# A change to a kernel

A Trainium2 kernel in raw Bass. Each change is traced through the code before it is run; then its result is given, and at the end why.

## The inputs

From the reference program:

~~~python
D_MODEL = 1024
BATCH = 1
SEQ = 512
DEPTH = 1
POOL_WINDOWS = (2, 4, 8, 16)
N_POOL_GROUPS = len(POOL_WINDOWS)
POOL_WIDTH = D_MODEL
POOL_GROUP = POOL_WIDTH // N_POOL_GROUPS
HEAD_DIM = 64
N_Q_HEADS = D_MODEL // HEAD_DIM
N_KV_HEADS = 2
GQA_GROUP = N_Q_HEADS // N_KV_HEADS
WINDOW = 128
BLOCK = 128
ROPE_DIM = HEAD_DIM // 4
ROPE_THETA = 500000.0
Q_WIDTH = N_Q_HEADS * HEAD_DIM
KV_WIDTH = N_KV_HEADS * HEAD_DIM
D_FF = 2816
CONV_WIDTH = 3
EPS = 1e-6
IN_WIDTH = POOL_WIDTH + Q_WIDTH + 2 * KV_WIDTH + 2 * D_MODEL
N_META = 16
GRID_W = 64
DN_HEADS = 4
DN_HEAD_DIM = 128
DN_WIDTH = DN_HEADS * DN_HEAD_DIM
DN_CHUNK = 64
CONV_W = 5
AT_Q_HEADS = 8
AT_KV_HEADS = 2
AT_HEAD_DIM = 64
AT_WIDTH = AT_Q_HEADS * AT_HEAD_DIM
AT_KV_WIDTH = AT_KV_HEADS * AT_HEAD_DIM
Q_BLOCK = 128
ROPE_THETA_2 = 10000.0
ROPE_AXIS_DIM = AT_HEAD_DIM // 2
D_FF_2 = 4 * D_MODEL
MIX_WIDTH = DN_WIDTH + AT_WIDTH
IN_COLS = 4 * DN_WIDTH + 4 * DN_HEADS + AT_WIDTH + 2 * AT_KV_WIDTH
def setup_inputs(seed=0):
    out = dict(first_inputs(seed))
    for name, value in second_inputs(seed + 1).items():
        if name != "x":
            out[name + "_2"] = value
    return out
def setup_inputs(seed=0):
    import zlib
    import numpy as np
    out = dict(_drawn_inputs(seed))
    spreads = {}
    factors = {'q_norm': 8.0,
     'k_norm': 8.0,
     'sinks': 53.69,
     'conv_b': 3.098,
     'dn_out_norm_2': 11.736,
     'q_norm_2': 24.29,
     'k_norm_2': 24.654,
     'norm_mix_pre_2': 2.869,
     'norm_mix_post_2': 4.116,
     'norm_mlp_pre_2': 15.132,
     'norm_mlp_post_2': 57.929}
    for name, (base, spread) in spreads.items():
        noise = np.random.default_rng([zlib.crc32(name.encode()), seed]).standard_normal(out[name].shape)
        drawn = base * np.exp(spread * noise) if base else spread * noise
        out[name] = __import__('jax').numpy.asarray(drawn.astype(out[name].dtype))
    for name, factor in factors.items():
        out[name] = (out[name] * factor).astype(out[name].dtype)
    return out
~~~

## The kernel

This version passes the check below. Parts that the changes do not touch are left out, as marked.

~~~python
from contextlib import ExitStack
import concourse.bass as bass
import numpy as np
from concourse import mybir
P = 128
F32 = mybir.dt.float32
F32R = mybir.dt.float32r
I32 = mybir.dt.int32
ALU = mybir.AluOpType
ACT = mybir.ActivationFunctionType
AX = mybir.AxisListType.X
T = 512
META = 16
L = META + T
HALF = L // 2
D = 1024
KT = D // P
# ... lines 18 to 20 left out
FF2 = 4 * D
FT2 = FF2 // P
NB = T // P
NLEV = 6
# ... lines 25 to 48 left out
_C = [("ident", P), ("blk64", P), ("rot2", P), ("swap", P), ("upto_f", P), ("upto_b", P),
      ("lev_f", (NLEV + 1) * P), ("lev_b", (NLEV + 1) * P),
      ("rows_f", NLEV + 1), ("rows_b", NLEV + 1)]
# ... lines 52 to 58 left out
def constants():
# ... lines 60 to 77 left out
    for n in range(NLEV + 1):
        b = 1 << n
        row, col = i[:, None] // b, i[None, :] // b
        lev.append(((row % 2 == 1) & (col == row - 1)).astype(np.float32))
    put("lev_f", np.concatenate([m.T for m in lev], 1))
    put("lev_b", np.concatenate(lev, 1))
    put("rows_f", np.stack([-((i >> n) % 2 == 0).astype(np.float32) for n in range(NLEV + 1)], 1))
    put("rows_b", np.stack([-((i >> n) % 2 == 1).astype(np.float32) for n in range(NLEV + 1)], 1))
    c1 = np.zeros((P, NC1), np.float32)
    for m in range(P):
        if m % 64 < 8:
            c1[m + 8, m] = -1.0
        elif m % 64 < 16:
            c1[m - 8, m] = 1.0
    k = np.arange(256)
    ok = (k[None, :] <= i[:, None] + P) & (i[:, None] + P - k[None, :] < P)
    c1[:, P:P + 256] = np.where(ok, 0.0, -1e30)
    for g, w in enumerate((2, 4, 8, 16)):
        c1[:, P + 256 + 16 * g:P + 272 + 16 * g] = np.minimum(np.arange(16) + 1, w)
    inv = np.float32(500000.0) ** (-np.arange(0, 16, 2, dtype=np.float32) / np.float32(16))
    c1[:, NC1 - 1] = np.where(i % 64 < 16, inv[i % 8], 0.0)
    t = np.arange(T)
    freqs = np.float32(10000.0) ** (-np.arange(16, dtype=np.float32) / np.float32(16))
    ang = np.zeros((P, L), np.float32)
    for m in range(P):
        x = (t // 64 if m % 64 < 32 else t % 64).astype(np.float32)
        ang[m, META:] = x * freqs[m % 16]
    return c, c1, np.concatenate([np.cos(ang), np.sin(ang)], 1).astype(np.float32)
def wait(eng, sem, value):
    if isinstance(value, int) and value <= 0:
        return
    eng.wait_ge(sem, value)
PE_M = ["A", "T", "P1", "XY1", "P2", "XY2", "P3", "XY3", "KV", "VN", "OS"]
DVE_M = ["D", "E", "X", "XY1", "XY2", "XY3", "KV", "O"]
# ... lines 112 to 124 stand in the diff
                f"XY{_n}": 25.5 + 9.5 * (_n - 1), f"XY{_n}v": 28.5 + 9.5 * (_n - 1)})
def in_order(meta, real, engine=""):
    work = [(100 * (st + d / 2) + DUE.get(name + engine, DUE.get(name)), st, d, name)
            for st in range(NB) for d in range(2) for name in real]
    return [(-1, d, name) for name in meta for d in range(2)] + [w[1:] for w in sorted(work, key=lambda w: w[0])]
class Steps:
    def __init__(self, eng, sem, base=0):
        self.eng, self.sem, self.base, self.n = eng, sem, base, 0
    def __call__(self, ins):
        ins.then_inc(self.sem, 1)
        self.n += 1
    def settle(self):
        self.eng.wait_ge(self.sem, self.base + self.n)
def build(nc, w_stream, w_ba, x_t, vec, cst, cst1, cst2, pos, out):
    ctx = ExitStack()
    with ctx:
        def sb(name, shape, dt=F32):
            return ctx.enter_context(nc.sbuf_tensor(name, shape, dt))
        def sem(name):
            return ctx.enter_context(nc.semaphore(name))
        ps = ctx.enter_context(nc.psum_tensor("ps", [P, 8, 512], F32))
        raw = [sb(f"raw{i}", [P, 8, P]) for i in range(2)]
        w_hi = [sb(f"w_hi{i}", [P, 8, P], F32R) for i in range(4)]
        w_lo = [sb(f"w_lo{i}", [P, 8, P], F32R) for i in range(4)]
        xT = sb("xT", [P, KT, L])
        h_hi = sb("h_hi", [P, KT, L], F32R)
# ... lines 151 to 157 left out
        arena = sb("arena", [P, AC])
# ... lines 159 to 212 left out
        DQ, DK, DV = ar(4, L), ar(4, L), ar(4, L)
# ... lines 214 to 216 left out
        G, BETA, BH, NBE, KD, EGL, GCC = (ar(5, 8) for _ in range(7))
# ... lines 218 to 230 left out
        lane = [{n: ar(4, P) for n in ("EM", "QE", "QD", "AT", "X", "Y", "P")} for _ in range(2)]
        ST = [ar(4, P) for _ in range(2)]
        head_sq = [lane[0][n].rearrange("p a b -> p (a b)") for n in ("EM", "X", "Y", "P")]
# ... lines 234 to 253 left out
        S = {n: sem(n) for n in names}
        dn_pe = [sem(f"dn_pe{i}") for i in range(2)]
        dn_v = [sem(f"dn_v{i}") for i in range(2)]
        dn_a = [sem(f"dn_a{i}") for i in range(2)]
        dn_p = [sem(f"dn_p{i}") for i in range(2)]
# ... lines 259 to 272 left out
        REAL = slice(META, L)
# ... lines 274 to 276 left out
        def _(sp):
            sp.dma_start(xT[:, 0:4, :], x_t[:, 0:4, :]).then_inc(S["x_loaded0"], 16)
            def load(i):
                for j in range(4):
                    if j >= 2:
                        sp.wait_ge(split_done[j - 2], i + 1)
                    elif not isinstance(i, int) or i > 0:
# ... lines 284 to 294 left out
                    sp.dma_start(rot1, cst1[:, 0:P]).then_inc(S["misc_loaded"], 16)
                    sp.dma_start(band[:], cst1[:, P:]).then_inc(S["misc_loaded"], 16)
                    sp.dma_start(posi, pos).then_inc(S["misc_loaded"], 16)
            N_FIRST = -(-U_AT2 // 4)
            rep(sp, N_FIRST, load)
            sp.wait_ge(S["h_ready"], 32)
            sp.dma_start(arena[:, p4 + 2 * L + 640:p4 + 4 * L + 640], cst2).then_inc(S["c2_loaded"], 16)
            sp.dma_start(wba32, w_ba).then_inc(S["ba_loaded"], 16)
            with sp.Fori(N_FIRST, N_UNITS // 4, 1) as i:
                load(i)
            for f in range(KT):
                sp.wait_ge(S["x_ready"], 24 + f + 1)
                sp.dma_start(out[:, f, :], xT[:, f, REAL]).then_inc(S["out_done"], 16)
            sp.wait_ge(S["out_done"], 16 * KT)
        @block.gpsimd
        def _(pool):
            def split(i):
                for j in range(4):
                    pool.wait_ge(raw_ready[j % 2], 16 * (2 * i + j // 2 + 1))
                    if not isinstance(i, int) or i > 0:
                        pool.wait_ge(unit_done[j], i)
                    pool.nop(nofuse=True)
                    pool.wait_ge(S["ones_ready"], 1)
                    pool.tensor_scalar(w_hi[j][:], raw[j % 2][:], 1.0, 1.0, ALU.mult, ALU.mult).then_inc(S["pool_step"], 1)
                    pool.wait_ge(S["pool_step"], 4 * i + j + 1)
                    pool.tensor_tensor(w_lo[j][:], raw[j % 2][:], w_hi[j][:], ALU.subtract).then_inc(split_done[j], 1)
            n = U_OUT2 // 4 + 1
# ... lines 322 to 330 stand in the diff
                            pool.wait_ge(dn_pe[d], pe_at(st, f"P{lev - 1}"))
                        pool.tensor_tensor(b["EM"], b["AT"], m.unsqueeze(1).to_broadcast([P, 4, P]), ALU.mult).then_inc(dn_p[d], 1)
            with pool.Fori(n, N_UNITS // 4, 1) as i:
                split(i)
        @block.scalar
        def _(act):
            step = Steps(act, S["act_step"])
            def a(o, i, f, **kw):
                return nc.scalar.activation(o, i, f, **kw)
            def square(n, f, src, cols):
                wait(act, S["sq_used"], 8 * n + f - 1)
                a(n_sq[:, f % 2, 0:cols], src, ACT.Square).then_inc(S["sq_ready"], 1)
            def inverse_root(src, tmp, dst, scale, bias, done):
                step(a(tmp, src, ACT.Ln, scale=scale, bias=bias))
                step.settle()
                a(dst, tmp, ACT.Exp, scale=-0.5).then_inc(done, 1)
            def log_set():
                act.preload_act_table_set("natural_log_exp_and_others")
            def root(n, src, w):
                if n in (1, 3):
                    act.wait_ge(S["sum_done"], (n + 1) // 2)
                else:
                    act.wait_ge(S["sq_used"], 8 * (n + 1))
                inverse_root(src, w(n_rs), w(n_ri), 1.0 / D, vcol("eps"), S["rs_ready"])
            def first(x):
                return x[:, 0:T]
            def high(n, cols):
                for f in range(KT):
                    act.wait_ge(S["hn_ready"], parts_before(n) + f + 1)
                    a(h_hi[:, f, cols], n_h[:, f % 2, 0:cols.stop - cols.start], ACT.Copy).then_inc(S["hi_ready"], 1)
# ... lines 361 to 369 left out
            a(rope_c, ab, ACT.Sin, scale=-1.0, bias=vcol("half_pi")).then_inc(S["rope_ready"], 1)
            for f in range(8):
                product(act, U_POOLIN + f)
                a(U[:, f, REAL], ps[:, f % 2, :], ACT.Copy).then_inc(S["tile_read"], 1)
            def qk_in(t, n, u, gain):
# ... lines 375 to 380 left out
                a(qgb[:, t % 2, :], ps[:, n % 2, :], ACT.Copy, scale=gain).then_inc(S["tile_read"], 1)
# ... lines 382 to 387 left out
            a(vT, ps[:, 1, :], ACT.Copy).then_inc(S["tile_read"], 1)
            qk_root(0)
            for t in range(1, 9):
                qk_in(t, 9 + t, U_Q + t - 1, vcol("q_norm"))
                if t == 1:
                    act.wait_ge(S["kb_done"], 1)
                    a(KB, ps[:, 6, :], ACT.Copy).then_inc(S["kb_ready"], 1)
                    act.wait_ge(S["v_turned"], 1)
                    a(vtok.rearrange("p a b -> p (a b)"), ps[:, 7, :], ACT.Copy).then_inc(S["v_ready"], 1)
# ... lines 397 to 399 left out
            def pooled_out(k):
                product(act, U_PM + k)
                for j in range(4):
                    a(U[:, 4 * k + j, REAL], ps[:, 2 + j, :], ACT.Copy, scale=vcol("pool_scale", 4 * k + j)).then_inc(S["pm_read"], 1)
            def gate(i):
# ... lines 405 to 409 left out
                if i < 8:
                    a(GA[:, i, :], ps[:, i % 2, :], ACT.Tanh, scale=0.5, bias=vcol("b_gate", 8 + i)).then_inc(S["tile_read"], 1)
                else:
                    wait(act, S["gp_done"], i - 9)
                    a(tg[:, i % 2, :], ps[:, i % 2, :], ACT.Tanh, scale=0.5, bias=vcol("b_gate", i - 8)).then_inc(S["tile_read"], 1)
# ... lines 415 to 425 left out
            def turned(n):
                act.wait_ge(S["pT_ready"], n + 1)
                wait(act, S["pv_done"], n)
                if n >= 4:
                    a(pT[:, 0, :], ps[:, 4, :], ACT.Copy)
                a(pT[:, 1, :], ps[:, 5, :], ACT.Copy).then_inc(S["pT_copied"], 1)
# ... lines 432 to 445 left out
            def up(i):
                for h in range(2):
                    j = 2 * i + h
                    for e, dst in ((0, cg), (1, cv)):
# ... lines 450 to 455 left out
                        a(dst[:, h, :], ps[:, q, :], ACT.Identity, scale=V[:, ds(j + VOFF["conv_w"] + 2 * 2 * FT + e * FT)],
# ... lines 457 to 460 left out
            def m_high(src, n0, cnt):
                def body(i):
                    for j in range(4):
# ... lines 464 to 468 left out
                        a(g_hi[:, j, :], src[:, ds(k), :].rearrange("p a b -> p (a b)"), ACT.Copy).then_inc(S["ms_hi"], 1)
# ... lines 470 to 476 left out
            for j in range(2):
                act.wait_ge(unit_done[(us + j) % 4], ring_before(us, j, 5))
                a(g_hi[:, j, :], M1[:, 20 + j, :], ACT.Copy).then_inc(S["ms_hi"], 1)
# ... lines 480 to 487 left out
            a(wba_hi[:, :, 0:16], wba32, ACT.Copy).then_inc(S["ba_split"], 1)
# ... lines 489 to 492 left out
            def k2_in(t, n, u, gain):
# ... lines 494 to 499 left out
                a(flat(val2[t % 2]), two(n), ACT.Copy, scale=gain).then_inc(S["t2_read"], 1)
# ... lines 501 to 506 left out
            a(flat(x5[:, 1, 0:L]), two(1), ACT.Copy).then_inc(S["t2_read"], 1)
# ... lines 508 to 510 left out
            a(flat(AKB), ps[:, 4:6, 0:HALF], ACT.Copy).then_inc(S["kb2_ready"], 1)
            act.wait_ge(S["v2_turned"], 1)
            a(avtok[:, 0:4, :].rearrange("p a b -> p (a b)"), ps[:, 6, :], ACT.Copy)
            a(avtok[:, 4, :], ps[:, 7, 0:P], ACT.Copy).then_inc(S["v2_ready"], 1)
# ... lines 515 to 519 left out
            a(bat.rearrange("p (a b) -> p a b", a=2), ps[0:16, 0:2, 0:HALF], ACT.Copy).then_inc(S["bat_ready"], 1)
# ... lines 521 to 523 left out
            a(tb[0], ps[:, 7, 0:80].rearrange("p (a b) -> p a b", b=16)[:, :, 0:8], ACT.Tanh, scale=0.5)
            log_set()
            a(tb[2], tb[2], ACT.Exp, scale=-1.0)
            a(small2[:, 8:16], V[:, VOFF["a_log"]:VOFF["a_log"] + 8], ACT.Exp).then_inc(S["tab_ready"], 1)
            act.wait_ge(S["ba_ready"], 2)
            a(NBE, tb[3], ACT.Ln).then_inc(S["tab_ready"], 1)
# ... lines 530 to 533 left out
            a(EGL, gl, ACT.Exp)
            a(tb[1], gc, ACT.Exp)
            a(KD, KD, ACT.Exp).then_inc(S["tab_ready"], 1)
# ... lines 537 to 540 left out
            def turned2(n):
                act.wait_ge(S["pT2_ready"], n + 1)
                wait(act, S["o2_done"], n)
                a(ppT[:, 0:4, :].rearrange("p a b -> p (a b)"), ps[:, 6, :], ACT.Copy)
                a(ppT[:, 4, :], ps[:, 7, 0:P], ACT.Copy).then_inc(S["pT2_copied"], 1)
            def dn_copy(d):
                product(act, U_DN2 + d)
                if d >= 12:
                    a(DZ[:, d - 12, 0:HALF - META], two(d)[:, 0, META:HALF], ACT.Copy)
                    a(DZ[:, d - 12, HALF - META:T], two(d)[:, 1, :], ACT.Copy).then_inc(S["t2_read"], 1)
                    return
                wait(act, S["dn_c"], d - 1)
                a(flat(x5[:, d % 2, 2:L + 2]), two(d), ACT.Copy).then_inc(S["t2_read"], 1)
                wait(act, S["dn_c"], d)
                act.wait_ge(S["t2_read"], 6 + d + 1)
                a(y5, x5[:, d % 2, 2:L + 2], ACT.Copy, scale=vcol("dconv", 24 + d)).then_inc(S["c_act"], 1)
            def dn_tanh(d):
                wait(act, S["dn_c"], d)
                act.wait_ge(S["dn_dve"], d + 1)
                a(e5, y5, ACT.Tanh, scale=0.5).then_inc(S["c_act"], 1)
# ... lines 561 to 568 left out
            for n in range(32):
# ... lines 570 to 579 left out
                elif d < 12:
# ... lines 581 to 583 left out
            dn_root(7)
            product(act, U_DN2 + 15)
            act.wait_ge(S["o2_read"], 16)
            for f in range(4):
                a(h_hi[:, 4 + f, REAL], AQ[:, f, :], ACT.Copy).then_inc(S["att_hi"], 1)
            if True:
                if True:
                    for st, d, name in in_order(ACT_M, ACT_R, "a"):
                        b, L0, L2 = lane[d], 4 * d, 4 * d + 2
                        r = slice(0, META if st < 0 else P)
                        w = META if st < 0 else P
                        if name == "E" and d == 0 and st >= 0:
                            act.wait_ge(S["t2_read"], 22)
                            wait(act, S["z_done"], st)
                            a(tz, DZ[:, st, :], ACT.Tanh, scale=0.5).then_inc(S["z_tanh"], 1)
                        if name == "E":
                            act.wait_ge(dn_v[d], dve_at(st, "D"))
                            if st >= 0:
                                a(b["QE"], ps[:, L0, :].rearrange("p (a b) -> p a b", b=P), ACT.Exp)
                            a(b["EM"][r, :, 0:w], b["EM"][r, :, 0:w], ACT.Exp).then_inc(dn_a[d], 1)
                        elif name[0] == "P":
                            act.wait_ge(dn_pe[d], pe_at(st, name))
                            if st < 0:
                                a(b["P"][r, :, 0:w], ps[r, L0, 0:4 * w].rearrange("p (a b) -> p a b", b=w), ACT.Copy
                                  ).then_inc(dn_a[d], 1)
                            else:
# ... lines 610 to 615 stand in the diff
            log_set()
            act.wait_ge(dn_v[0], dve_at(NB - 1, "O"))
            act.wait_ge(dn_v[1], dve_at(NB - 1, "O"))
            for h in range(4):
                a(head_sq[h], OD[:, h, :], ACT.Square).then_inc(S["on_sq"], 1)
            def head_high(h):
                act.wait_ge(S["hn_ready"], parts_before(4) + h + 1)
                a(h_hi[:, h, REAL], n_h[:, h % 2, 0:T], ACT.Copy).then_inc(S["hi_ready"], 1)
            for h in range(4):
                act.wait_ge(S["on_ss"], h + 1)
                inverse_root(ps[:, 2 + h, :], head_sq[h], head_sq[h], 1.0 / P, vcol("eps"), S["on_rs"])
                if h:
                    head_high(h - 1)
            head_high(3)
            mixb = F2
            for f in range(KT):
                product(act, U_OUT2 + f)
                if f == 0:
                    act.wait_ge(S["h_ready"], parts_before(5))
                a(mixb[:, f, :], ps[:, f % 2, :], ACT.Copy)
                square(3, f, ps[:, f % 2, :], T)
            root(3, ps[:, 7, :], first)
            for f in range(KT):
                act.wait_ge(S["x_ready"], 16 + f + 1)
                square(4, f, xT[:, f, REAL], T)
            root(4, ps[:, 7, :], first)
# ... lines 642 to 660 left out
        def _(pe):
# ... lines 662 to 758 left out
            def scores(n):
                blk, g, par = n // 4, n // 2 % 2, n % 2
# ... lines 761 to 763 left out
                c = slice((blk - 1) * P, (blk + 1) * P) if blk else slice(0, P)
                for m in range(4):
                    o = 256 * (m % 2) + (0 if blk else P)
                    last = mm(ps[:, 2 + m // 2, o:256 * (m % 2) + 256], Q[r, 4 * g + m, blk * P:(blk + 1) * P], K[r, c],
                              start=True, stop=True)
                last.then_inc(S["s_ready"], 1)
            def turn(n):
                blk = n // 4
                pe.wait_ge(S["p_ready"], n + 1)
                wait(pe, S["pT_copied"], n)
                for kb in range(0 if blk else 1, 2):
# ... lines 775 to 778 left out
            def values(n):
                blk, g, par = n // 4, n // 2 % 2, n % 2
                pe.wait_ge(S["pT_copied"], n + 1)
                wait(pe, S["o_read"], n // 2 - 1)
                kbs = range(0 if blk else 1, 2)
                for kb in kbs:
                    last = mm(ps[64 * par:64 * par + 64, 6 + n // 2 % 2, :], vtok[:, blk - 1 + kb, 64 * g:64 * g + 64],
# ... lines 786 to 804 left out
            def up(i):
                for q in range(4):
                    if isinstance(i, int) and q < 2:
                        if q == 0:
                            tile_pair(U_UP, 2, [[ps[:, 0, :]], [ps[:, 1, :]]])
                        continue
# ... lines 811 to 865 left out
            for b in range(5):
                c0 = META + P * b if b < 4 else 0
                last = nc.tensor.transpose(ps[:, 6 + b // 4, (b % 4) * P:(b % 4) * P + P], x5[:, 1, c0:c0 + P], cst_ap("ident"))
# ... lines 869 to 882 left out
            for b in range(5):
                c0 = META + P * b if b < 4 else 0
                last = nc.tensor.transpose(ps[:, 7, 16 * b:16 * b + 16], bat[:, c0:c0 + P], cst_ap("ident")[0:16, 0:16])
            last.then_inc(S["ba_done"], 1)
            def scores2(n):
                blk, h = n // 8, n % 8
# ... lines 889 to 892 left out
                for c in range(2):
                    last = mm(ps[:, 4 + c, 0:HALF], AQ[r, h // 2, blk * P:(blk + 1) * P], K[r, halves[c]], start=True, stop=True)
                last.then_inc(S["s2_ready"], 1)
            def turn2(n):
# ... lines 897 to 899 left out
                for b in range(5):
                    c0 = META + P * b if b < 4 else 0
                    last = nc.tensor.transpose(ps[:, 6 + b // 4, (b % 4) * P:(b % 4) * P + P],
                                               pp[n % 2][:, c0:c0 + P], cst_ap("ident"))
                last.then_inc(S["pT2_ready"], 1)
            def values2(n):
# ... lines 906 to 909 left out
                for b in range(5):
                    r = slice(0, P if b < 4 else META)
# ... lines 912 to 944 left out
            mm(sums[:, 4, :], cst_ap("upto_f")[0:META, :], G[0:META, 4, :], start=True, stop=True)
            last = mm(ps[:, 6, 72:80], ones[0:META, :], G[0:META, 4, :], start=True, stop=True)
# ... lines 947 to 963 left out
            if True:
                if True:
                    for st, d, name in in_order(PE_M, PE_R):
                        meta = st < 0
                        w = META if meta else P
                        r = slice(0, w)
                        b = lane[d]
                        L0, L1, L2, L3 = (ps[:, 4 * d + n, :] for n in range(4))
                        blk = 4 if meta else (3 - st if d else st)
                        c0 = 0 if meta else META + P * blk
                        cols = slice(c0, c0 + w)
                        U_ = cst_ap("upto_b" if d and not meta else "upto_f")
                        prev = pe_at(st, name) - 1
                        def hd(bank, h, w=w):
                            return bank[r, h * w:(h + 1) * w]
                        if name == "A":
                            wait(pe, dn_v[d], dve_at(st - 1, "O") if st > 0 else (dve_at(-1, "O") if st == 0 else 0))
                            for h in range(4):
                                gb = G[r, blk, 4 * d + h:4 * d + h + 1].to_broadcast([w, w])
                                bb = BETA[r, blk, 4 * d + h:4 * d + h + 1].to_broadcast([w, w])
                                mm(hd(L0, h) if meta else L0[:, h * P:(h + 1) * P], gb, U_[r, r], start=True, stop=True)
                                mm(hd(L1, h), bb, cst_ap("ident")[r, r], start=True, stop=True)
                                mm(hd(L2, h), DK[:, h, cols], DK[:, h, cols], start=True, stop=True)
                                last = mm(hd(L3, h), DK[:, h, cols], DQ[:, h, cols], start=True, stop=True)
                        elif name == "T":
                            pe.wait_ge(dn_v[d], dve_at(st, "E"))
                            for h in range(4):
                                if meta:
                                    last = mm(hd(L2, h), b["X"][r, h, r], cst_ap("ident")[r, r], start=True, stop=True)
                                else:
                                    last = nc.tensor.transpose(hd(L2, h), b["X"][:, h, :], cst_ap("ident"))
                        elif name[0] == "P":
# ... lines 996 to 1002 stand in the diff
                        elif name[:2] == "XY":
                            n = int(name[2:])
                            pe.wait_ge(dn_a[d], act_at(st, f"P{n}"))
                            final = n == (3 if meta else NLEV)
                            for h in range(4):
                                if not final:
                                    mm(hd(L1, h), b["Y"][r, h, r], b["P"][r, h, r], start=True, stop=True)
                                last = mm(hd(L2, h), b["P"][r, h, r], b["Y"][r, h, r], start=True, stop=True)
                        elif name == "KV":
                            pe.wait_ge(dn_v[d], dve_at(st, "XY3" if meta else "XY6"))
                            kc = slice(c0, c0 + P)
                            for h in range(4):
                                nc.tensor.transpose(L0[:, h * P:(h + 1) * P], DK[:, h, kc], cst_ap("ident"))
                                last = nc.tensor.transpose(L3[:, h * P:(h + 1) * P], DV[:, h, kc], cst_ap("ident"))
                        elif name == "KS":
                            for h in range(4):
                                last = mm(L1[:, h * P:(h + 1) * P], DK[:, h, cols], ST[d][:, h, :], start=True, stop=True)
                        elif name == "VN":
                            pe.wait_ge(dn_v[d], dve_at(st, "KV" if meta else "R"))
                            R = b["X"] if meta else b["P"]
                            for h in range(4):
                                last = mm(L2[r, h * P:(h + 1) * P], b["Y"][r, h, r], R[r, h, :], start=True, stop=True)
                        elif name == "OS":
                            pe.wait_ge(dn_a[d], act_at(st, "VN"))
                            for h in range(4):
                                hc = slice(h * P, (h + 1) * P)
                                if not meta:
                                    mm(L3[:, hc], ST[d][:, h, :], b["QE"][:, h, :], start=True, stop=False)
                                    mm(L3[:, hc], b["EM"][:, h, :], b["QD"][:, h, :], start=False, stop=True)
                                last = mm(L0[:, hc], b["AT"][r, h, :], b["EM"][r, h, :], start=True, stop=True)
                        last.then_inc(dn_pe[d], 1)
# ... lines 1034 to 1046 left out
            def up2(i):
                for q in range(4):
                    if isinstance(i, int) and q < 2:
                        if q == 0:
                            tile_pair(U_UP2, 5, [[ps[:, 0, :]], [ps[:, 1, :]]])
                        continue
# ... lines 1053 to 1066 left out
        def _(dve):
# ... lines 1068 to 1088 left out
            v.memset(U[:, :, 0:META], 0.0)
# ... lines 1090 to 1104 left out
            step(v.tensor_scalar(ab, ab, big, None, ALU.add))
# ... lines 1106 to 1109 left out
            for c, dst in ((6.28125, nrd), (0.0019340515136718750, ang), (1.2556659146e-06, nrd)):
                step(v.scalar_tensor_tensor(out=dst, in0=ab, scalar=-c, in1=src, op0=ALU.mult, op1=ALU.add))
# ... lines 1112 to 1118 left out
            def windows(g):
# ... lines 1120 to 1123 left out
                for n in range(g + 1):
                    dst = (W0, W1)[n % 2]
                    lo = 2 * d - 1
                    step(v.tensor_tensor(dst[:, :, lo:L], src[:, :, lo:L], src[:, :, lo - d:L - d], ALU.add))
# ... lines 1128 to 1130 left out
                cnt = cnt16[:, 16 * g:16 * g + 16].unsqueeze(1).to_broadcast([P, 2, 16])
                step(v.tensor_tensor(other[:, :, 0:16], src[:, :, META:META + 16], cnt, ALU.mult))
                step.settle()
                step(v.tensor_tensor(u2[:, :, META:META + 16], other[:, :, 0:16], u2[:, :, META:META + 16], ALU.subtract))
                v.scalar_tensor_tensor(out=u2[:, :, META + 16:L], in0=src[:, :, META + 16:L], scalar=1.0 / d,
                                       in1=u2[:, :, META + 16:L], op0=ALU.mult, op1=ALU.subtract).then_inc(S["win_ready"], 1)
# ... lines 1137 to 1145 left out
            def qk(t):
# ... lines 1147 to 1154 left out
                step(v.tensor_tensor(t1, t1, t2, ALU.add))
# ... lines 1156 to 1176 left out
            def masked_max(n):
# ... lines 1178 to 1182 left out
                m = band[:, lo:256].unsqueeze(1).to_broadcast([P, 4, 256 - lo])
                v.tensor_tensor(s, ps[:, 2:4, :].rearrange("p a (b c) -> p (a b) c", c=256)[:, :, lo:256], m, ALU.add
# ... lines 1185 to 1193 left out
                v.tensor_tensor(small[:, b + 4:b + 8], small[:, b:b + 4], hs, ALU.add).then_inc(S["mx_ready"], 1)
            def normalise(n):
# ... lines 1196 to 1200 left out
                step(v.tensor_tensor(den, den, small[:, b + 12:b + 16], ALU.add))
# ... lines 1202 to 1204 left out
                v.tensor_tensor(s, s, den.unsqueeze(2).to_broadcast([P, 4, 256 - lo]), ALU.mult).then_inc(S["p_ready"], 1)
            def gate_pool(i):
                dve.wait_ge(S["tile_read"], 26 + i + 1)
                dve.wait_ge(S["pm_read"], 8)
                v.scalar_tensor_tensor(out=U[:, i, REAL], in0=tg[:, i % 2, :], scalar=1.0, in1=U[:, i, REAL],
                                       op0=ALU.add, op1=ALU.mult).then_inc(S["gp_done"], 1)
            def attn_out(n):
                blk, g = n // 4, n // 2 % 2
                dve.wait_ge(S["pv_done"], n + 1)
                dve.wait_ge(S["tile_read"], 18 + 4 * g + 4)
                ga = GA[:, 4 * g:4 * g + 4, blk * P:(blk + 1) * P]
                v.scalar_tensor_tensor(out=ga, in0=ga, scalar=1.0, in1=ps[:, 6 + n // 2 % 2, :].rearrange("p (a b) -> p a b", b=P),
                                       op0=ALU.add, op1=ALU.mult).then_inc(S["o_read"], 1)
# ... lines 1218 to 1231 left out
            def mixed(f, dst):
# ... lines 1233 to 1236 left out
                v.scalar_tensor_tensor(out=dst, in0=GA[:, f, :], scalar=0.5, in1=U[:, f, REAL], op0=ALU.mult, op1=ALU.add
                                       ).then_inc(S["hn_ready"], 1)
            parts(1, REAL, mixed)
            def add_squares(n, f):
# ... lines 1241 to 1245 left out
                v.tensor_tensor(n_rs[:, 0:T], n_rs[:, 0:T] if f > 1 else n_sq[:, 0, 0:T], n_sq[:, f % 2, 0:T], ALU.add
                                ).then_inc(S["sq_used"], 2 if f == 1 else 1)
            for f in range(KT):
                product(dve, U_OUT + f)
                v.tensor_tensor(xT[:, f, REAL], xT[:, f, REAL], ps[:, f % 2, :], ALU.add).then_inc(S["x_ready"], 1)
# ... lines 1251 to 1255 left out
            def up(i):
                for h in range(2):
                    j = 2 * i + h
                    for e, dst in ((0, cg), (1, cv)):
# ... lines 1260 to 1262 left out
                        v.scalar_tensor_tensor(out=dst[:, h, 1:T], in0=ps[:, q, 0:T - 1], scalar=V[:, ds(j + (w + 2 * FT))],
                                               in1=dst[:, h, 1:T], op0=ALU.mult, op1=ALU.add).then_inc(S["dve_up"], 1)
                        dve.wait_ge(S["dve_up"], 4 * i + q + 1)
                        v.scalar_tensor_tensor(out=dst[:, h, 2:T], in0=ps[:, q, 0:T - 2], scalar=V[:, ds(j + w)],
                                               in1=dst[:, h, 2:T], op0=ALU.mult, op1=ALU.add).then_inc(S["up_read"], 1)
# ... lines 1268 to 1286 left out
            for f in range(KT):
                v.tensor_tensor(xT[:, f, REAL], xT[:, f, REAL], ps[:, f, :], ALU.add).then_inc(S["x_ready"], 1)
            dve.wait_ge(S["rs_ready"], 3)
            parts(3, slice(0, L), gained("mix_pre", slice(0, L)))
            some = cst_ap("ident").unsqueeze(1).to_broadcast([P, KT, P])
# ... lines 1292 to 1298 left out
            for t in range(5):
# ... lines 1300 to 1306 left out
                step(v.tensor_tensor(y5, y5, x5[:, 0, 0:L], ALU.add))
# ... lines 1308 to 1316 left out
            def row(name):
                return V[:, VOFF[name]:VOFF[name] + 8].unsqueeze(1).to_broadcast([P, 5, 8])
            step(v.tensor_tensor(tb[1], a_ps, row("dt_bias"), ALU.add))
# ... lines 1320 to 1324 left out
            v.tensor_scalar(tb[3], tb[2], 1.0, None, ALU.add).then_inc(S["ba_ready"], 1)
# ... lines 1326 to 1335 left out
            step(v.tensor_tensor(GCC, GCC, tb[1], ALU.add))
            step.settle()
            dve.wait_ge(S["tab_ready"], 2)
            step(v.tensor_tensor(GCC, GCC, NBE, ALU.add))
            step.settle()
            v.scalar_tensor_tensor(out=G, in0=GCC, scalar=-1.0, in1=small2[:, 8:16].unsqueeze(1).to_broadcast([P, 5, 8]),
                                   op0=ALU.mult, op1=ALU.mult).then_inc(S["ba_ready"], 1)
            step(v.tensor_scalar(BETA, tb[0], 0.5, 0.5, ALU.mult, ALU.add))
# ... lines 1344 to 1348 left out
            v.tensor_tensor(KD, ps[:, 6, 40:80].rearrange("p (a b) -> p a b", b=8), GCC, ALU.subtract).then_inc(S["ba_ready"], 1)
            dve.wait_ge(S["tab_ready"], 3)
            step(v.scalar_tensor_tensor(out=NBE, in0=tb[1], scalar=-1.0, in1=BETA, op0=ALU.mult, op1=ALU.mult))
# ... lines 1352 to 1362 left out
            def out2(n):
                if n % 2:
                    dve.wait_ge(S["o2_done"], n + 1)
                    blk, h = n // 8, n % 8
                    v.tensor_copy(AQ[:, h // 2, blk * P:(blk + 1) * P], ps[:, 7, 256:256 + P]).then_inc(S["o2_read"], 1)
            def conv(d):
                dve.wait_ge(S["c_act"], 2 * d + 1)
                dve.wait_ge(S["pads_ready"], 1)
                for n, j in enumerate((0, 1, 3, 4)):
                    ins = v.scalar_tensor_tensor(out=y5, in0=x5[:, d % 2, j:j + L], scalar=vcol("dconv", 12 * j + d), in1=y5,
                                                 op0=ALU.mult, op1=ALU.add)
# ... lines 1374 to 1378 left out
            def silu(d):
                dve.wait_ge(S["dn_dve"], d + 1)
                dve.wait_ge(S["c_act"], 2 * d + 2)
                v.scalar_tensor_tensor(out=(DQ, DK, DV)[d // 4][:, d % 4, :], in0=e5, scalar=1.0, in1=y5, op0=ALU.add,
                                       op1=ALU.mult).then_inc(S["dn_c"], 1)
            def dn_square(d):
                x = (DQ if d < 4 else DK)[:, d % 4, :]
                wait(dve, S["dn_ss"], d - 1)
                v.tensor_tensor((s5, y5)[d % 2], x, x, ALU.mult).then_inc(S["dn_sq"], 1)
            def conv_norm(d):
                dst = (DQ if d < 4 else DK)[:, d % 4, :]
# ... lines 1390 to 1416 left out
            if True:
                if True:
                    for st, d, name in in_order(DVE_M, DVE_R, "v"):
                        meta = st < 0
                        w = META if meta else P
                        r = slice(0, w)
                        b = lane[d]
                        L0, L1, L2, L3 = (ps[:, 4 * d + n, :].rearrange("p (a b) -> p a b", b=P) for n in range(4))
                        if meta:
                            S0, S1, S2, S3 = (ps[r, 4 * d + n, 0:4 * w].rearrange("p (a b) -> p a b", b=w) for n in range(4))
                        else:
                            S0, S1, S2, S3 = L0, L1, L2, L3
                        blk = 4 if meta else (3 - st if d else st)
                        c0 = META + P * blk
                        EM, X, Y, AT = (b[n][r, :, r] for n in ("EM", "X", "Y", "AT"))
                        U_ = cst_ap("upto_b" if d and not meta else "upto_f")[r, r].unsqueeze(1).to_broadcast([w, 4, w])
                        eye = cst_ap("ident")[r, r].unsqueeze(1).to_broadcast([w, 4, w])
                        def level(n):
                            m = cst_ap("lev_b" if d and not meta else "lev_f", P, P * n)
                            return m[r, r].unsqueeze(1).to_broadcast([w, 4, w])
                        def col(t, w2):
                            return t[r, blk, 4 * d:4 * d + 4].unsqueeze(2).to_broadcast([w, 4, w2])
                        if name == "X" and d == 0 and not meta:
                            dve.wait_ge(S["z_tanh"], st + 1)
                            v.scalar_tensor_tensor(out=DZ[:, st, :], in0=tz, scalar=1.0, in1=DZ[:, st, :], op0=ALU.add,
                                                   op1=ALU.mult).then_inc(S["z_done"], 1)
                        if name == "D":
                            dve.wait_ge(dn_pe[d], pe_at(st, "A"))
                            if st == 0:
                                step(v.memset(b["P"], 0.0))
                            step(v.tensor_tensor(EM, S0, col(GCC, w), ALU.subtract))
                            step.settle()
                            last = v.tensor_scalar(EM, EM, 0.0, None, ALU.min)
                        elif name == "E":
# ... lines 1451 to 1457 stand in the diff
                            step(v.tensor_tensor(AT, S2, EM, ALU.mult))
                            step.settle()
                            step(v.tensor_tensor(AT, AT, S1, ALU.mult))
                            step.settle()
                            step(v.tensor_tensor(X, AT, level(0), ALU.mult))
                            step.settle()
                            last = v.tensor_tensor(Y, eye, X, ALU.subtract)
                        elif name == "X":
                            dve.wait_ge(dn_pe[d], pe_at(st, "T"))
                            if meta:
                                step(v.tensor_tensor(EM, AT, level(1), ALU.mult))
                            last = v.tensor_tensor(X, eye, S2, ALU.subtract)
                        elif name[:2] == "XY":
                            n = int(name[2:])
                            dve.wait_ge(dn_pe[d], pe_at(st, name))
                            if meta:
                                if n < 3:
                                    step(v.tensor_tensor(X, X, S1, ALU.subtract))
                                    step(v.tensor_tensor(EM, AT, level(n + 1), ALU.mult))
                                last = v.tensor_tensor(Y, Y, S2, ALU.subtract)
                            else:
                                if n < NLEV:
                                    x = pair_half(X, n, d)
                                    step(v.tensor_tensor(x, x, pair_half(S1, n, d), ALU.subtract))
                                y = pair_half(Y, n, 1 - d)
                                last = v.scalar_tensor_tensor(out=y, in0=pair_half(S2, n, 1 - d),
                                                              scalar=cst_ap("rows_b" if d else "rows_f", 1, n), in1=y,
                                                              op0=ALU.mult, op1=ALU.add)
# ... lines 1486 to 1500 stand in the diff
                                last = v.tensor_copy(ST[d], L0)
                            else:
                                o = OD[:, :, blk * P:(blk + 1) * P]
                                if st < 2:
# ... lines 1505 to 1515 stand in the diff
                                            op0=ALU.mult, op1=ALU.mult))
            step.settle()
            def heads(f, dst):
                dve.wait_ge(S["on_rs"], f + 1)
                v.tensor_tensor(dst, DZ[:, f, :], head_sq[f], ALU.mult).then_inc(S["hn_ready"], 1)
            parts(4, REAL, heads, 4)
            mixb = F2
            def add_normed(src, name, f):
                step(v.scalar_tensor_tensor(out=src[:, f, :], in0=src[:, f, :], scalar=vcol(name, f), in1=n_ri[:, 0:T],
                                            op0=ALU.mult, op1=ALU.mult))
                step.settle()
                v.tensor_tensor(xT[:, f, REAL], xT[:, f, REAL], src[:, f, :], ALU.add).then_inc(S["x_ready"], 1)
            for f in range(KT):
                add_squares(3, f)
            dve.wait_ge(S["rs_ready"], 4)
            for f in range(KT):
                add_normed(mixb, "mix_post", f)
            dve.wait_ge(S["rs_ready"], 5)
            parts(5, REAL, gained("mlp_pre", REAL))
            def up2(i):
                for q in range(4):
                    dve.wait_ge(S["relu_ready"], 4 * i + q + 1)
                    v.tensor_tensor(M2[:, ds(4 * i + q), :].rearrange("p a b -> p (a b)"), rb[:, q, :], rb[:, q, :], ALU.mult
                                    ).then_inc(S["m2_ready"], 1)
            rep(dve, FT2 // 4, up2)
            dve.wait_ge(S["m2_ready"], FT2)
# ... lines 1542 to 1558 left out
def kernel(**inputs):
    import concourse.bacc as _bacc
    from concourse.bass_utils import run_bass_kernel_spmd as _run
    I = {k: np.asarray(v) for k, v in inputs.items()}
    w_in, w_up, w_in2 = I["w_in"][0], I["w_up"][0], I["w_in_2"][0]
    t_in = _tiles(w_in)
    t_up = np.stack([_tiles(w_up[:, :FF]), _tiles(w_up[:, FF:])], 1).reshape(2 * FT, P, D)
    pool = I["w_pool"][0].reshape(2, 2, 2, P, 2, P).transpose(0, 3, 1, 4, 2, 5).reshape(2, P, D)
    t_at = _tiles(w_in2[:, 2064:2832])
    stream = np.concatenate([
        t_in[0:8], t_in[16:18], t_in[8:16], pool, t_in[26:34], t_in[18:26], _tiles(I["w_out"][0]), t_up,
        I["w_down"][0].reshape(FT, P, D), t_at[4:6], t_at[0:4], _tiles(w_in2[:, 0:2048]), _tiles(I["w_out_2"][0]),
        _tiles(I["w_up_2"][0]), I["w_down_2"][0].reshape(FT2, P, D)])
# ... lines 1572 to 1594 left out
    return r.results[0]["out_0"].transpose(2, 1, 0).reshape(1, T, D)
~~~

## The check

Each version is built for the chip and then run in the instruction-level simulator with its race detector on. The run must end, and the outputs must be finite and agree with the reference within bounds. A version can fail by a data race, a semaphore race, a deadlock, NaN or inf, wrong values, a read of memory that it has not written, or a refusal by the build. The simulator fills memory that was never written with NaN and refuses most reads of bytes that still belong to an earlier tile.

## Change 1, to the kernel above

~~~diff
--- before.py
+++ after.py
@@ -112,13 +112,13 @@
 ACT_M = ["E", "P1", "P2", "P3", "VN"]
 PE_R = ["A", "T"] + [f"{s}{n}" for n in range(1, 7) for s in ("P", "XY")] + ["KV", "KS", "VN", "OS"]
 DVE_R = ["D", "E", "X"] + [f"XY{n}" for n in range(1, 7)] + ["KV", "R", "O"]
-ACT_R = ["E"] + [f"P{n}" for n in range(1, 7)] + ["VN"]
+ACT_R = ["E"] + [f"P{n}" for n in range(1, 7)] + ["KV", "VN"]
 def _stage(meta, real):
     def at(st, name):
         return meta.index(name) + 1 if st < 0 else len(meta) + st * len(real) + real.index(name) + 1
     return at
 pe_at, dve_at, act_at = _stage(PE_M, PE_R), _stage(DVE_M, DVE_R), _stage(ACT_M, ACT_R)
-DUE = {"A": 0, "D": 5, "Ea": 7, "E": 8, "T": 18, "X": 20, "KV": 79, "KVv": 82, "KS": 80, "R": 84, "VN": 87, "VNa": 89, "OS": 91,
+DUE = {"A": 0, "D": 5, "Ea": 7, "E": 8, "T": 18, "X": 20, "KV": 79, "KVv": 82, "KVa": 82, "QE": 21, "KS": 80, "R": 84, "VN": 87, "VNa": 89, "OS": 91,
        "O": 96}
 for _n in range(1, NLEV + 1):
     DUE.update({f"EM{_n}": 22 + 9.5 * (_n - 1) - 2, f"P{_n}": 22 + 9.5 * (_n - 1), f"P{_n}a": 24 + 9.5 * (_n - 1),
@@ -322,9 +322,14 @@
             rep(pool, n, split)
             if True:
                 if True:
-                    for st, d, name in in_order([], [f"EM{n}" for n in range(1, NLEV + 1)]):
+                    for st, d, name in in_order([], ["EM1", "QE"] + [f"EM{n}" for n in range(2, NLEV + 1)]):
+                        b = lane[d]
+                        if name == "QE":
+                            c0 = META + P * (3 - st if d else st)
+                            pool.wait_ge(dn_v[d], dve_at(st, "E"))
+                            pool.tensor_tensor(b["QE"], b["QE"], DQ[:, :, c0:c0 + P], ALU.mult).then_inc(dn_p[d], 1)
+                            continue
                         lev = int(name[2:])
-                        b = lane[d]
                         m = cst_ap("lev_b" if d else "lev_f", P, P * lev)
                         pool.wait_ge(dn_v[d], dve_at(st, "E"))
                         if lev > 1:
@@ -610,6 +615,13 @@
                                 a(pair_half(b["P"], int(name[1:]), d),
                                   pair_half(ps[:, L0, :].rearrange("p (a b) -> p a b", b=P), int(name[1:]), d), ACT.Copy
                                   ).then_inc(dn_a[d], 1)
+                        elif name == "KV":
+                            act.wait_ge(dn_pe[d], pe_at(st, name))
+                            act.wait_ge(dn_p[d], (NLEV + 1) * (st + 1))
+                            blk = 3 - st if d else st
+                            for h in range(4):
+                                k = a(b["AT"][:, h, :], ps[:, L0, h * P:(h + 1) * P], ACT.Copy, scale=KD[:, blk, 4 * d + h:4 * d + h + 1])
+                            k.then_inc(dn_a[d], 1)
                         elif name == "VN":
                             act.wait_ge(dn_pe[d], pe_at(st, name))
                             a(b["EM"][r, :, :], ps[r, L2, :].rearrange("p (a b) -> p a b", b=P), ACT.Copy).then_inc(dn_a[d], 1)
@@ -996,7 +1008,7 @@
                             n = int(name[1:])
                             pe.wait_ge(dn_v[d], dve_at(st, "X" if n == 1 else f"XY{n - 1}"))
                             if not meta:
-                                pe.wait_ge(dn_p[d], NLEV * st + n)
+                                pe.wait_ge(dn_p[d], (NLEV + 1) * st + n + (n > 1))
                             pe.wait_ge(dn_a[d], act_at(st, "E" if n == 1 else f"P{n - 1}"))
                             for h in range(4):
                                 last = mm(hd(L0, h), b["EM"][r, h, r], b["X"][r, h, r], start=True, stop=True)
@@ -1451,7 +1463,7 @@
                             dve.wait_ge(dn_a[d], act_at(st, "E"))
                             step(v.tensor_tensor(EM, EM, U_, ALU.mult))
                             if not meta:
-                                step(v.tensor_tensor(b["QE"], b["QE"], DQ[:, :, c0:c0 + P], ALU.mult))
+                                pass
                             step.settle()
                             if not meta:
                                 step(v.tensor_tensor(b["QD"], S3, EM, ALU.mult))
@@ -1486,15 +1498,19 @@
                         elif name == "KV":
                             dve.wait_ge(dn_pe[d], pe_at(st, "KV"))
                             if not meta:
-                                dve.wait_ge(dn_p[d], NLEV * (st + 1))
-                            step(v.tensor_tensor(b["AT"][r], L0[r], col(KD, P), ALU.mult))
+                                dve.wait_ge(dn_p[d], (NLEV + 1) * (st + 1))
+                            if meta:
+                                step(v.tensor_tensor(b["AT"][r], L0[r], col(KD, P), ALU.mult))
                             last = v.tensor_tensor(b["X"][r], L3[r], col(BH, P), ALU.mult)
                         elif name == "R":
                             dve.wait_ge(dn_pe[d], pe_at(st, "KS"))
                             dve.wait_ge(dn_v[d], dve_at(st, "KV"))
-                            step(v.tensor_tensor(b["P"], L1, col(NBE, P), ALU.mult))
-                            step.settle()
-                            last = v.tensor_tensor(b["P"], b["P"], b["X"], ALU.add)
+                            for h in range(4):
+                                last = v.scalar_tensor_tensor(out=b["P"][:, h, :], in0=L1[:, h, :],
+                                                              scalar=NBE[:, blk, 4 * d + h:4 * d + h + 1], in1=b["X"][:, h, :],
+                                                              op0=ALU.mult, op1=ALU.add)
+                                if h < 3:
+                                    step(last)
                         elif name == "O":
                             dve.wait_ge(dn_pe[d], pe_at(st, "OS"))
                             if meta:
@@ -1505,11 +1521,14 @@
                                     step(v.tensor_copy(o, L3))
                                 else:
                                     step(v.tensor_tensor(o, o, L3, ALU.add))
-                                egl = EGL[:, blk, 4 * d:4 * d + 4].unsqueeze(2).to_broadcast([P, 4, P])
-                                step(v.tensor_tensor(ST[d], ST[d], egl, ALU.mult))
-                                step.settle()
-                                last = v.tensor_tensor(ST[d], ST[d], L0, ALU.add)
+                                for h in range(4):
+                                    last = v.scalar_tensor_tensor(out=ST[d][:, h, :], in0=ST[d][:, h, :],
+                                                                  scalar=EGL[:, blk, 4 * d + h:4 * d + h + 1],
+                                                                  in1=L0[:, h, :], op0=ALU.mult, op1=ALU.add)
+                                    if h < 3:
+                                        step(last)
                         last.then_inc(dn_v[d], 1)
+            step.settle()
             dve.wait_ge(S["z_done"], 4)
             for f in range(4):
                 step(v.scalar_tensor_tensor(out=DZ[:, f, :], in0=OD[:, f, :], scalar=vcol("dn_norm"), in1=DZ[:, f, :],
~~~

### Trace

1. Hunks in the diff's order.
- Tables: `ACT_R` gains `"KV"`, so each real stage has 8 ACT entries instead of 7. `DUE` gains `"KVa": 82` and `"QE": 21`.
- Pool: a `QE` entry goes between `EM1` and `EM2`. It multiplies `b["QE"]` by a `DQ` slice and increments `dn_p[d]`, which now gets 7 per stage.
- ACT: a new `KV` branch reads PSUM bank `4*d` and `KD`, writes `b["AT"]`, and increments `dn_a[d]` once.
- PE: the `P` wait becomes `(NLEV + 1) * st + n + (n > 1)`.
- DVE `E`: the `QE` multiply goes.
- DVE `KV`: the `dn_p` constant changes, and the `AT` multiply stays only for meta.
- DVE `R`: two instructions and a settle become four fused per-head ones.
- DVE `O`: the same for `ST[d]`. A `step.settle()` follows the loop.

2. Do the new counts of `dn_p` agree? With `engine=""` the dues are EM1 20, QE 21, EM2 29.5 and EM6 67.5, so one lane's order is EM1, QE, EM2..EM6.
- At stage 0 the values are EM1 1, QE 2, EM2 3, EM6 7. PE waits for 1 at n=1, 3 at n=2 and 7 at n=6.
- At stage 2 they are 15, 16, 17 and 21. PE waits for 14+1=15, 14+2+1=17 and 14+6+1=21.
- At stage 3, EM6 gives 28, and both KV waits ask for 7*4=28.
- Lane 1's EM1 is due at 70, after lane 0's EM6 at 67.5, and each lane has its own semaphore.

The counts match on every trip.

3. Can QE's increment meet the wait meant for EM1? EM1 and QE now issue back to back with no wait between them. The Trainium skill's GPSIMD page says each core starts instruction N+1 only after its own share of N, and completion needs all eight cores. QE therefore cannot complete before EM1. The two also touch different buffers, so the core-to-core hazard named there does not arise.

4. Is `b["QE"]` ready for Pool? ACT writes it in `E` just before the `EM` activation that increments `dn_a`. DVE `E` waits for that, and Pool waits for `dve_at(st, "E")`. `DQ` is already read by PE in `A`, which precedes `D` and `E`.
The reader is PE `OS`, `b["QE"][:, h, :]`. PE's `P2` wait for 7*st+3 needs QE's increment, since EM1 and EM2 supply only two of the three, and `OS` follows on PE. ACT's overwrite at st+1 waits for `D`, then `A`, then `O` of st, which waits for `OS`. Reads and overwrites are both ordered.

5. Is Pool's new instruction legal? `b["QE"]` is [128,4,128] in the SBUF arena, and `DQ[:, :, c0:c0 + P]` has the same shape. No PSUM operand is involved. The name `b` is set before the branch, and `continue` skips the parse of `name[2:]`.

6. ACT's table: E 1, P1..P6 2..7, KV 8, VN 9..., taken relative to one another, need renumbering because VN is the eighth real entry after E..P6 and KV. Corrected in the next step.

7. Within a stage the positions are E 1, P1..P6 2..7, KV 8 and VN 9, so there are 9 real entries rather than the 8 stated in step 1 (formerly 8). `len(real)` supplies the stride: after five meta entries, stage 0 is 6..14 and stage 1 starts at 15. Dues 7, 24..71.5, 82 and 89 keep that order, and each branch increments once. Every wait uses `act_at`, so the base moves with it.

8. Does ACT `KV` read and write safely?
- It waits for `pe_at(st, "KV")`, whose increment is on the last transpose after those into L0 and L3.
- It waits for `7 * (st + 1)`, so EM6 has read `AT`. DVE's write of `AT` in `E` precedes EM1.
- PE `OS` reads `AT` after `act_at(st, "VN")`, which counts KV first.
- The next writer of `AT`, DVE `E` at st+1, comes after `A`, hence after `O` and `OS`.
- Only the fourth activation increments. The skill gives ScalarE as strict FIFO, and the base has the same form in `E`, QE followed by the incremented EM.
- `KD` came from ACT's own `Exp`. DVE waited for `tab_ready` 3 before its stage work, and ACT `E` waits for DVE `D`, closing the same-engine read after write. DVE lines between are left out.

9. Is there a bank conflict? ACT reads bank 4d, DVE `KV` reads 4d+3, and PE `KS` writes 4d+1. The skill's PSUM page forbids two engines in one bank and quadrant; these are three banks. `OS` is the next writer of L0 and L3. It waits for ACT VN, behind PE VN, behind DVE `R`, behind DVE `KV`, so neither read is still open.

10. Does ACT's new entry close a cycle of waits? ACT KV of lane 0 (82) waits for PE KV (79), which waits for DVE XY6 (76). Ahead of PE's 79 stand lane 1's P1 (72) and XY1 (75.5), which needs ACT P1 of lane 1 (74), queued before 82. Pool's EM6 is at 67.5. DVE R (84) needs KS (80), PE VN 87, ACT VN 89. Every wait points to an earlier due.

11. DVE `R` loses a settle. Each fused head reads L1, `NBE[:, blk, ...]` as a [128,1] scalar, and `X`, covered by the retained `dve_at(st, "KV")` wait. There is one PSUM tensor input. The heads are disjoint, so none reads another's output. PE VN waits on the fourth; the base's `XY` likewise leaves the stepped `x` unsettled behind an incremented `y`. `P`'s readers ended before PE KV.

12. DVE `O` loses a settle too. Could `o` be read stale in `tensor_tensor(o, o, L3)`? Lane 0 st 2 (due 296) reads block 2, written by lane 1 st 1 (246). Between them lane 1's `D` of st 2 (255) runs `step.settle()`. Lane 1 st 3 reads block 0, written at due 96, with many settles between. `ST` is read only after `OS`, whose `A` waited for the previous `O`. The final `OD` reads on DVE follow the added `step.settle()`. ACT's `Square` waits on the last head's increment, behind `o` on the same queue.

13. Arithmetic: `L1*NBE + X`, `ST*EGL + L0` and `L0*KD` per column equal the former expressions. DVE `E` still settles EM before using it in QD and AT.

14. Weighing: no fault survives. The riskiest new access is ACT's write of `b["AT"]` while Pool may still read it, closed by `act.wait_ge(dn_p[d], (NLEV + 1) * (st + 1))`, with `OS` behind `act_at(st, "VN")`. The forecast is that the version passes.

Verdict before the run: it passes the check (chance of passing: 90 in 100).

### Result

The version passed the check.

## Why change 1 passed

A near version failed with a data race:

~~~text
RaceCondition: Single-core race (core 0)
READ(arena) without proper synchronization with prior op WRITE(arena) which is Pool instruction #279, but this READ is only synchronized with Pool instructions through #278.
Prior Instruction I-251 :  PL TensorTensor wait:S[dn_v0]>=10 out=[dt.float32@arena_set+12936:[[22080, 128], [1, 512]]] in=[dt.float32@arena_set+14472:[[22080, 128], [1, 512]], dt.float32@C_set+896:[[2574, 128], [0, 4], [1, 128]]] op=AluOpType.mult  update:S[dn_p0]++1
[cut]
~~~

From that version to this one:

~~~diff
--- before.py
+++ after.py
@@ -119,5 +119,5 @@
     return at
 pe_at, dve_at, act_at = _stage(PE_M, PE_R), _stage(DVE_M, DVE_R), _stage(ACT_M, ACT_R)
-DUE = {"A": 0, "D": 5, "Ea": 7, "E": 8, "T": 18, "X": 20, "KV": 79, "KVv": 82, "KVa": 82, "QE": 13, "KS": 80, "R": 84, "VN": 87, "VNa": 89, "OS": 91,
+DUE = {"A": 0, "D": 5, "Ea": 7, "E": 8, "T": 18, "X": 20, "KV": 79, "KVv": 82, "KVa": 82, "QE": 21, "KS": 80, "R": 84, "VN": 87, "VNa": 89, "OS": 91,
        "O": 96}
 for _n in range(1, NLEV + 1):
@@ -1529,4 +1529,5 @@
                                         step(last)
                         last.then_inc(dn_v[d], 1)
+            step.settle()
             dve.wait_ge(S["z_done"], 4)
             for f in range(4):
~~~

Seven Pool increments per lane and stage share `dn_p[d]`, and PE tells them apart only by count. For `P1` the wait `(NLEV + 1) * st + n + (n > 1)` is 7*st+1, so the stage's first increment must be `EM1`'s. `"QE": 21` ensures that: `EM1` is due at 20 and `EM2` at 29.5, giving EM1, QE, EM2.

The near version had `"QE": 13`. QE then raised the count to 1 and EM1 to 2, while PE's wait for 1 was unchanged. The message fits. Its prior write waits for `S[dn_v0]>=10`, which is `dve_at(0, "E")` (8+1+1). It multiplies by a mask from `C_set` broadcast over 4, and updates `dn_p0`: this is EM1 of lane 0, stage 0. The READ is synchronized only through #278, likely QE, one short of #279. The reader is likely PE's `P1` matmul on `b["EM"]`; the message as printed does not name it.

The deciding rule comes from the code and the message: a count orders a reader only behind the increments needed to reach it. On a chip (not run), `P1` could use an `EM` that EM1 had not finished, if DVE's `X` came first.

The `step.settle()` also added between the versions guards DVE's later reads of `OD`. The Pool message says nothing about it.

The trace in hindsight. The forecast was right. Step 2 decided it: EM1 20, QE 21, EM2 29.5, counts 1, 2, 3 against waits 1 and 3.
Step 1, "8 ACT entries instead of 7": 9 instead of 8. Step 6, "VN is the eighth real entry": ninth. Step 7 corrected both.
Step 3, "no wait between them": the QE branch runs `pool.wait_ge(dn_v[d], dve_at(st, "E"))`, already met by EM1's own wait.
Step 12, "`ST` is read only after `OS`": PE reads `ST[d]` in `KS` and in `OS` itself, both after `A`'s wait for the previous `O`.
Step 8 left the DVE lines between unread. The pass settles, for the simulator, the removed settles and ACT's `AT` write.

To carry over. When a new instruction increments a semaphore whose readers wait by count, sort the issue order from the table that sets it and confirm that each waited value includes the increment of the instruction whose output is read.
